# A change to a kernel

A Trainium2 kernel in raw Bass. Each change is traced through the code before it is run; then its result is given, and at the end why.

## The inputs

From the reference program:

~~~python
D_MODEL = 1024
BATCH = 1
SEQ = 256
DEPTH = 2
GRID_W = 64
CTX_LEN = 256
CHUNK = 64
GLA_HEADS = 4
GLA_DK = 64
GLA_DV = 128
GLA_GATE_RANK = 16
GLA_GATE_TAU = 16.0
ATT_Q_HEADS = 8
ATT_KV_HEADS = 2
ATT_HEAD_DIM = 64
ATT_GROUP = ATT_Q_HEADS // ATT_KV_HEADS
ROPE_AXIS_DIM = ATT_HEAD_DIM // 2
ROPE_THETA = 10000.0
Q_BLOCK = 128
HGRN_HEADS = 8
HGRN_DF = 128
HGRN_DV = D_MODEL // HGRN_HEADS
D_FF = ((8 * D_MODEL + 3 * 256 - 1) // (3 * 256)) * 256
EVEN_SIZES = (GLA_HEADS * GLA_DK, GLA_HEADS * GLA_DK, GLA_HEADS * GLA_DV, GLA_HEADS * GLA_DV, 2 * GLA_GATE_RANK,
              ATT_Q_HEADS * ATT_HEAD_DIM, ATT_KV_HEADS * ATT_HEAD_DIM, ATT_KV_HEADS * ATT_HEAD_DIM)
ODD_SIZES = (HGRN_HEADS * HGRN_DF,) * 3 + (HGRN_HEADS * HGRN_DV,) * 2
EVEN_MIX = GLA_HEADS * GLA_DV + ATT_Q_HEADS * ATT_HEAD_DIM
ODD_MIX = HGRN_HEADS * HGRN_DV
N_EVEN = (DEPTH + 1) // 2
N_ODD = DEPTH // 2
EPS = 1e-6
ADA_CHUNKS = 6
H_A = 8
Q_LORA = 256
KV_LORA = 128
NOPE_DIM = 64
def setup_inputs(seed=0):
    out = dict(first_inputs(seed))
    for name, value in second_inputs(seed + 1).items():
        if name != "x":
            out[name + "_2"] = value
    return out
def setup_inputs(seed=0):
    import zlib
    import numpy as np
    out = dict(_drawn_inputs(seed))
    spreads = {}
    factors = {'norm_post_mix': 3.748,
     'norm_pre_ffn': 3.39,
     'norm_post_ffn': 4.23,
     'gla_b_gate': 8.0,
     'gla_out_norm': 5.585,
     'att_q_norm': 8.0,
     'att_k_norm': 8.0,
     'hgrn_lower_bounds': 8.0,
     'hgrn_out_norm': 6.597,
     'norm1_g_2': 8.0,
     'norm2_g_2': 6.705,
     'mla_q_norm_g_2': 8.0,
     'mla_w_uq_2': 4.082,
     'mla_kv_norm_g_2': 8.0,
     'mla_qn_g_2': 8.0,
     'mla_kn_g_2': 8.0,
     's5_a_re_f_2': 64.0,
     's5_a_im_f_2': 59.496,
     's5_b_re_f_2': 64.0,
     's5_b_im_f_2': 64.0,
     's5_c_re_f_2': 64.0,
     's5_c_im_f_2': 64.0,
     's5_log_dt_f_2': 64.0,
     's5_a_re_b_2': 64.0,
     's5_a_im_b_2': 59.832,
     's5_b_re_b_2': 64.0,
     's5_b_im_b_2': 64.0,
     's5_c_re_b_2': 64.0,
     's5_c_im_b_2': 64.0,
     's5_log_dt_b_2': 64.0}
    for name, (base, spread) in spreads.items():
        noise = np.random.default_rng([zlib.crc32(name.encode()), seed]).standard_normal(out[name].shape)
        drawn = base * np.exp(spread * noise) if base else spread * noise
        out[name] = jnp.asarray(drawn.astype(out[name].dtype))
    for name, factor in factors.items():
        out[name] = (out[name] * factor).astype(out[name].dtype)
    return out
~~~

## The kernel

This version passes the check below. Parts that the changes do not touch are left out, as marked.

~~~python
from contextlib import ExitStack
import itertools
import math
import numpy as np
import concourse.bass as bass
from concourse import mybir
F32 = mybir.dt.float32
F32R = mybir.dt.float32r
U8 = mybir.dt.uint8
ALU = mybir.AluOpType
ACT = mybir.ActivationFunctionType
AX = mybir.AxisListType
D = 1024
KT = 8
T = 512
TC = 256
# ... lines 17 to 22 left out
    at = 0
# ... lines 24 to 39 left out
    at = 0
# ... lines 41 to 47 left out
    early, at = at, stay
# ... lines 49 to 53 left out
NSTAY, NEARLY, NLATE = _cst_layout()
NCST = NSTAY + 3200
# ... lines 56 to 59 left out
    def then_inc(self, sem, step):
        return self
BLANK = Blank()
class Events:
    def __init__(self, nc, ctx):
        self.nc, self.ctx = nc, ctx
        self.sems, self.n, self.at, self.bank, self.ends = {}, {}, {}, {}, {}
# ... lines 67 to 71 left out
    def up(self, name, key, step):
# ... lines 73 to 79 left out
class Engine:
    def __init__(self, p, name, e, core=None, stage="start"):
        self.p, self.E, self.name, self.e, self.stage = p, p.E, name, e, stage
        self.core = {"seen": {}, "table": None, "turn": {}, "free": {}, "frees": {}} if core is None else core
        self.kind = stage.split(".")[-1]
        self.own = None
    def on(self, stage):
        return type(self)(self.p, self.name, self.e, self.core, stage)
    def sig(self, *key, bank=None):
        name = f"{self.kind}_{self.name}"
        n = self.E.up(name, (self.stage,) + key if key else None, 1)
        self.own = (name, n)
        if self.E.counting:
            self.E.ends[self.stage, self.name] = (name, n)
        if bank is not None:
            self.E.bank[(self.stage,) + key] = bank
        return self.E.sem(name), 1
    def wait_ge(self, *key, of=None):
        key = (of or self.stage,) + key if key else None
        if key is None:
            if self.own is not None:
                self._wait(*self.own)
            return None
        if key in self.E.at or not self.E.counting:
            self._wait(*self.E.at[key])
        return self.p.ps[self.E.bank[key]] if key in self.E.bank else None
# ... lines 106 to 110 left out
    def fence(self, *stages):
        for (stage, _), (name, n) in list(self.E.ends.items()):
            if stage in stages and not self.E.counting:
                self._wait(name, n)
        self.core["free"], self.core["turn"] = {}, {}
    def clear(self):
        self.core["free"], self.core["turn"] = {}, {}
class Pe(Engine):
    def mm(self, out, w, x, start, stop):
        if self.e is None:
            return BLANK
        return self.e.matmul(out, w, x, start=start, stop=stop, skip_group_check=True)
# ... lines 123 to 126 left out
    def tr(self, out, a):
        if self.e is None:
            return BLANK
        return self.e.transpose(out, a, self.p.c("ident"))
# ... lines 131 to 141 left out
class Vec(Engine):
    def tt(self, out, a, b, op):
        return BLANK if self.e is None else self.e.tensor_tensor(out, a, b, op)
    def mul(self, out, a, b):
        return self.tt(out, a, b, ALU.mult)
# ... lines 147 to 150 left out
    def ts(self, out, a, s1, op0, s2=None, op1=None):
        if self.e is None:
            return BLANK
        return self.e.tensor_scalar(out, a, s1, None, op0) if op1 is None else self.e.tensor_scalar(out, a, s1, s2, op0, op1)
    def stt(self, out, a, s, b, op0, op1):
        return BLANK if self.e is None else self.e.scalar_tensor_tensor(out=out, in0=a, scalar=s, in1=b, op0=op0, op1=op1)
# ... lines 157 to 164 left out
    def scan(self, out, a, b, op=ALU.add):
# ... lines 166 to 175 left out
    def act(self, out, a, func, scale=1.0, bias=0.0, accum=None):
        self.table(func)
        if self.e is None:
            return BLANK
        if accum is None:
            return self.e.activation(out, a, func, bias=bias, scale=scale)
        return self.e.activation(out, a, func, bias=bias, scale=scale, accum_out=accum)
    def copy(self, out, a, scale=None):
        if self.e is None:
            return BLANK
        return self.e.activation(out, a, ACT.Copy) if scale is None else self.e.activation(out, a, ACT.Copy, scale=scale)
# ... lines 187 to 215 left out
        self.X = sb("X", [128, KT, T])
        self.H = sb("H", [128, KT, T])
# ... lines 218 to 221 left out
        self.RS = sb("RS", [128, T])
# ... lines 223 to 234 left out
        self.PS = ctx.enter_context(nc.psum_tensor("ps", [128, 8, 512], F32))
        self.ps = [self.PS[:, i, :] for i in range(8)]
# ... lines 237 to 240 left out
    def v(self, name, i=0, n=1):
        a, _ = VEC[name]
        return self.vec[:, a + i:a + i + n]
    def c(self, name, n=None, p0=0, p1=128):
        a, w = CST[name]
        return self.cst[p0:p1, a:a + (w if n is None else n)]
# ... lines 247 to 266 left out
    def __init__(self, room, at=0, end=None):
        self.room, self.at, self.end = room, at, end
# ... lines 269 to 287 left out
    def act(self, act):
        act = act.on(self.name)
        act.wait_ge("vec")
        act.act(self.e, self.src, ACT.Exp, scale=-1.0).then_inc(*act.sig("exp"))
# ... lines 292 to 306 left out
class Mods:
    def __init__(self, p, n, W, bias, blk, l, pre, post, pre2, post2, pause, bufs, more_bufs=None, kn=2):
# ... lines 309 to 311 left out
        self.bias = VEC[bias][0] + 48 * l
        self.M, self.CO = p.MM[n % 2], p.COS[n % 2]
        self.loads = 3 * self.nq
        self.at = [bufs[g % len(bufs)] if g < 4 or more_bufs is None else more_bufs[g % len(more_bufs)] for g in range(self.loads)]
# ... lines 316 to 331 left out
    def wait_co(self, e, j):
        e.wait_ge("co", of=self.name(self.rows[j][0]))
# ... lines 334 to 371 left out
    def act(self, act, parts=(0, 1, 2)):
        for r in parts:
            for _ in range((self.nq - 1) * (1 + self.pause) + 1):
                yield
            self.copy_act(act, r)
            for _ in range(self.pause):
                yield
            yield
            yield
            yield
    def cols_dve(self, dve, r):
        p, M, e = self.p, self.M, dve.on(self.name(r))
        e.wait_ge("turned")
# ... lines 385 to 390 left out
        for j, (part, idx, name, one) in enumerate(self.rows):
# ... lines 392 to 406 left out
class Norm:
    def __init__(self, p, stage, n0, j, shift, mods, x=None, context=None, two=False):
        self.p, self.stage, self.n0, self.j, self.shift, self.mods = p, stage, n0, j, shift, mods
        self.x, self.bank = x, 6 if x is None else 0 if x[0] != "odd.res" else 3
        self.context, self.two = context, two
        self.s0 = n0 if context is None else TC
        self.first = p.room(11264, T)
    def coeffs(self, t, w):
        return self.mods.CO[:, self.j, w, t:t + 1], self.mods.M[:, 8 * self.shift + t, w:w + 1]
    def pe(self, pe):
        p, a = self.p, self.s0
        pe.vacant(self.bank)
        for t in range(1, KT, 2) if self.two else range(KT):
            pe.wait_ge("two" if self.two else "sq", t)
# ... lines 421 to 424 left out
    def pool(self, pool):
        if self.two:
            for t in range(1, KT, 2):
                pool.wait_ge("sq", t)
                a, b = self.p.H[:, t - 1, self.n0:T], self.p.H[:, t, self.n0:T]
                pool.add(a, a, b).then_inc(*pool.sig("two", t))
    def context_act(self, act):
        p, act = self.p, act.on(self.stage)
        act.wait_ge(*self.context[1:], of=self.context[0])
        for t in range(KT):
            act.act(p.H[:, t, 0:TC], p.X[:, t, 0:TC], ACT.Square).then_inc(*act.sig("csq", t))
# ... lines 436 to 442 left out
    def context_root(self, act, ps):
        p, act = self.p, act.on(self.stage)
        act.wait_ge("csum")
        act.act(p.RS[:, 0:TC], ps[:, TC:T], ACT.Ln, scale=1.0 / D, bias=p.eps()).then_inc(*act.sig("clnsum"))
        act.wait_ge("clnsum")
        act.act(p.RS[:, 0:TC], p.RS[:, 0:TC], ACT.Exp, scale=-0.5).then_inc(*act.sig("crstd"))
    def head_act(self, act, meanwhile=None):
        p, a, rs = self.p, self.s0, self.p.RS[:, self.s0 - self.n0:T - self.n0]
        for t in range(KT):
            if self.x is not None:
                act.wait_ge(*self.x[1:], t, of=self.x[0])
            act.act(p.H[:, t, a:T], p.X[:, t, a:T], ACT.Square).then_inc(*act.sig("sq", t))
# ... lines 455 to 457 left out
        act.act(rs, p.ps[self.bank][:, 0:T - a], ACT.Ln, scale=1.0 / D, bias=p.eps()).then_inc(*act.sig("lnsum"))
        act.wait_ge()
        act.act(rs, rs, ACT.Exp, scale=-0.5).then_inc(*act.sig("rstd"))
    def act_shift(self, act, t):
        p, n0 = self.p, self.n0
        act.wait_ge("xn", t)
        for w, a, b in halves(n0):
            sc, sh = self.coeffs(t, w)
            i = act.act(p.H[:, t, a:b], p.H[:, t, a:b], ACT.Identity, scale=sc, bias=sh)
        i.then_inc(*act.sig("h", t))
# ... lines 468 to 478 left out
    def dve_one(self, dve, t):
        p, n0, n = self.p, self.n0, T - self.n0
        dve.mul(p.H[:, t, n0:T], p.X[:, t, n0:T], p.RS[:, 0:n]).then_inc(*dve.sig("xn", t))
    def dve_shift(self, dve, t):
        p, n0 = self.p, self.n0
        self.mods.wait_co(dve, self.j)
        dve.wait_ge("xn", t)
        for w, a, b in halves(n0):
            sc, sh = self.coeffs(t, w)
            i = dve.ts(p.H[:, t, a:b], p.H[:, t, a:b], sc, ALU.mult, sh, ALU.add)
        i.then_inc(*dve.sig("h", t))
# ... lines 490 to 493 left out
    def act_part(self, act, k):
        p, n0, n = self.p, self.n0, T - self.n0
        act.wait_ge("h", k)
        act.copy(p.HP[:, 0, k, 0:n], p.H[:, k, n0:T]).then_inc(*act.sig("hi", k))
    def dve_part(self, dve, k):
# ... lines 499 to 501 left out
        dve.sub(p.HP[:, 1, k, 0:n], p.H[:, k, n0:T], p.HP[:, 0, k, 0:n].bitcast(F32)).then_inc(*dve.sig("hp", k))
    def flow_act(self, act, pieces):
# ... lines 504 to 506 left out
        for t in range(KT):
            if t == 0:
                act.wait_ge("xn", 0)
                for w, a, b in halves(self.n0):
                    sc, sh = self.coeffs(0, w)
# ... lines 512 to 519 left out
    def flow_dve(self, dve, pieces):
# ... lines 521 to 523 left out
        for t in range(KT):
            if t == 0:
                dve.mul(self.first[:, 0:T - n0], p.X[:, 0, n0:T], p.RS[:, 0:T - n0]).then_inc(*dve.sig("xn", 0))
                self.mods.wait_co(dve, self.j)
                dve.wait_ge("xn", 0)
                for w, a, b in halves(n0):
                    sc, sh = self.coeffs(0, w)
                    i = dve.ts(p.H[:, 0, a:b], self.first[:, a - n0:b - n0], sc, ALU.mult, sh, ALU.add)
                i.then_inc(*dve.sig("h", 0))
                continue
            self.dve_one(dve, t)
            if t % 2 == 0:
                self.dve_shift(dve, t)
            if t:
                self.dve_part(dve, t - 1)
            if t == 2:
                pieces.norm_dve(dve, 1)
# ... lines 541 to 546 stand in the diff
        self.groups = ((0, 1), (2, 3), (4, 5), (6, 7)) if down.add else ((0, 1, 2, 3, 4, 5), (6, 7))
        self.bank = 0 if down.banks is None else 4
        self.late = 6 if n0 == 0 else 8
        self.context = None
    def pe(self, pe):
# ... lines 552 to 556 left out
        for g, group in enumerate(self.groups):
            pe.wait_ge("added", group[-1])
            i = pe.mm(p.ps[self.bank][:, 0:n], p.c("ones"), self.sq[:, group[0], 0:n], g == 0, g == len(self.groups) - 1)
# ... lines 560 to 569 left out
    def gate_act(self, act, t):
# ... lines 571 to 573 left out
        y, Y = self.src_of(t), self.down.Y
# ... lines 575 to 578 left out
    def gate_dve(self, dve, t):
        self.mods.wait_co(dve, self.j)
        dve.wait_ge("sq", t)
        y, Y = self.src_of(t), self.down.Y
# ... lines 583 to 586 left out
    def act(self, act):
        p, n0, n, act = self.p, self.n0, T - self.n0, act.on(self.name)
        for t in range(KT):
            if self.down.add:
                act.wait_ge("y", t)
            else:
                act.wait_ge("sum", self.down.c, t, of=self.src)
            act.act(self.sq[:, t, 0:n], self.src_of(t), ACT.Square).then_inc(*act.sig("sq", t))
        for t in range(4, self.late):
            self.gate_act(act, t)
        act.wait_ge("sumsq")
        rs = p.RS[:, n0:T]
        act.act(rs, p.ps[self.bank][:, 0:n], ACT.Ln, scale=1.0 / D, bias=p.eps()).then_inc(*act.sig("lnsum"))
        act.wait_ge("lnsum")
        act.act(rs, rs, ACT.Exp, scale=-0.5).then_inc(*act.sig("rstd"))
        for t in range(self.late, KT):
            self.gate_act(act, t)
        if self.context is not None:
            self.context.context_root(act, p.ps[self.bank])
# ... lines 606 to 613 left out
    def block(self, e, t):
        p, n0, Y = self.p, self.n0, self.down.Y
        e.wait_ge("rstd")
        e.wait_ge("gated", t)
        e.mul(Y[:, t, :], Y[:, t, :], p.RS[:, n0:T]).then_inc(*e.sig("yn", t))
        e.wait_ge("yn", t)
        e.add(p.X[:, t, n0:T], p.X[:, t, n0:T], Y[:, t, :]).then_inc(*e.sig("x", t))
    def dve(self, dve):
        n, Y, dve = T - self.n0, self.down.Y, dve.on(self.name)
# ... lines 623 to 625 left out
        for t in range(KT):
            if self.down.add:
                ps = dve.wait_ge("sum", self.down.c, t, of=self.src)[:, 0:n]
                dve.add(Y[:, t, :], ps, Y[:, t, :]).then_inc(*dve.sig("y", t))
# ... lines 630 to 637 left out
class Pieces:
# ... lines 639 to 657 left out
    def act_part(self, act, x):
        if x < len(self.list):
# ... lines 660 to 663 left out
            elif self.prior is not None:
                act.wait_ge("used", max(y for y in range(len(self.prior.list)) if y % 4 == x), of=self.prior.name)
# ... lines 666 to 703 left out
def out_loads(W, order):
    def load(ks):
        part = lambda i: lambda s: s[:, 1024 * i:1024 * i + 1024]
# ... lines 707 to 762 left out
        for a, (kind, c0, m, at, _) in enumerate(blocks):
# ... lines 764 to 812 left out
        b, ps = e.take()
# ... lines 814 to 817 left out
    def act(self, e):
        u = self.u
        ps = e.wait_ge("out", u, 0)
        for g in range(2):
            for h in range(2):
                i = e.copy(self.keys[64 * h:64 * h + 64, g, :], ps[64 * g:64 * g + 64, :])
        i.then_inc(*e.sig("taken", u, 0))
        ps = e.wait_ge("out", u, 1)
        e.copy(self.wide, ps[:, :]).then_inc(*e.sig("taken", u, 1))
        ps = e.wait_ge("out", u, 2)
        e.copy(self.z, ps[:, :]).then_inc(*e.sig("taken", u, 2))
    def turned_act(self, e):
        ps = e.wait_ge("turned")
        e.copy(self.values.rearrange("p j x -> p (j x)"), ps[:, :]).then_inc(*e.sig("values"))
class Down:
    def __init__(self, p, c, kt, n, x, bufs, Y, add=False, last=False, resid=None, banks=None):
        self.p, self.c, self.kt, self.n, self.x, self.bufs, self.Y, self.add, self.last, self.resid = p, c, kt, n, x, bufs, Y, add, last, resid
# ... lines 835 to 839 left out
    def row_pe(self, pe, k, y, ts=tuple(range(KT))):
# ... lines 841 to 878 left out
    def act(self, act, ahead, ready, beside=()):
        beside = iter(beside)
        for k in range(self.kt):
            next(ahead)
            self.act_part(act, k + 3, ready)
            next(beside, None)
        self.end_act(act)
# ... lines 886 to 917 left out
class OutProj:
    def __init__(self, p, n, W, MIX, n0, norm, mods, order, ready, prior=None, free=None, banks=None):
# ... lines 920 to 940 left out
    def row_pe(self, pe, k):
        ts = tuple(range(KT)) if k or self.down.banks else (3, 4, 5, 0, 1, 2, 6, 7)
# ... lines 943 to 948 left out
    def act(self, act, x0, k0):
        for k in range(KT):
            self.some_act(act, [k] if k >= x0 else [], [k] if k >= k0 else [])
        self.down.end_act(act.on(self.name))
        if self.resid:
            self.resid.act(act)
# ... lines 955 to 960 left out
class Swiglu:
    def __init__(self, p, l, n0, x, mods, prep=None):
        self.p, self.name, self.x, self.n0, self.n, self.prep = p, f"ffn{l}.up", x, n0, T - n0, prep
# ... lines 964 to 970 left out
        Y = p.H[:, :, n0:T]
# ... lines 972 to 981 left out
        self.norm = Norm(p, self.name, n0, 2, 3, mods, x)
# ... lines 983 to 1006 left out
    def act(self, act):
        n, e = self.n, act.on(self.name)
        self.norm.flow_act(e, self.pieces)
        ahead = self.pieces.act_ahead(e)
        for c, (a, b) in enumerate(self.parts):
            ready = lambda e, k, a=a: e.wait_ge("taken", (a + k) // 2, 2 * (k % 2) + 1)
            for g in range(a // 2, b // 2):
                for _ in range(4):
                    next(ahead)
                if g == b // 2 - 1:
                    self.downs[c].begin_act(e, ready)
                for m in range(2):
                    ps = e.wait_ge("out", g, 2 * m)
                    if g:
                        e.wait_ge("taken", g - 1, 2 * m + 1)
                    e.act(self.tmp[m], ps[:, 0:n], ACT.Silu).then_inc(*e.sig("taken", g, 2 * m))
            self.downs[c].act(e, ahead, ready, self.end_act(act) if self.down.c == c else ())
        self.resid.act(act)
# ... lines 1025 to 1054 left out
    def __init__(self, p, l, n0, x, mods, prep=None):
        self.p, self.name, self.x, self.n0, self.n, self.prep = p, f"mlp{l}.up", x, n0, T - n0, prep
# ... lines 1057 to 1070 left out
        self.norm = Norm(p, self.name, n0, 2, 3, mods, x, two=n0 == 0)
# ... lines 1072 to 1090 left out
    def act(self, act):
        n, e = self.n, act.on(self.name)
        self.norm.flow_act(e, self.pieces)
        ahead = self.pieces.act_ahead(e)
        for c, (a, b) in enumerate(self.parts):
            ready = lambda e, k, a=a: e.wait_ge("squared", a + k)
            for g in range(a // 4, b // 4):
                for _ in range(4):
                    next(ahead)
                if g == b // 4 - 1:
                    self.downs[c].begin_act(e, ready)
                if c and g == a // 4:
                    e.wait_ge("xp", c - 1, self.downs[c - 1].kt - 1)
                for m in range(4):
                    ps = e.wait_ge("out", g, m)
                    e.act(self.G[:, 4 * g + m - a, :], ps[:, 0:n], ACT.Relu).then_inc(*e.sig("taken", g, m))
            self.downs[c].act(e, ahead, ready)
# ... lines 1108 to 1131 left out
    def __init__(self, p, name, loads, mods, outs, x=None, context=None):
        self.p, self.name, self.outs, self.early = p, name, outs, x is None
        self.pieces = Pieces(p, name, loads)
        self.norm = Norm(p, name, 0, 0, 0, mods, x, context)
# ... lines 1136 to 1153 left out
    def act(self, e):
        if self.early:
            self.norm.mods.wait_co(e, self.norm.j)
            for t in range(KT):
                if t % 2 == 1:
                    self.norm.act_shift(e, t)
                if t in self.FIRST:
                    self.pieces.act_part(e, self.FIRST.index(t))
                self.norm.act_part(e, t)
        else:
            self.norm.flow_act(e, self.pieces)
        ahead = self.pieces.act_ahead(e)
        small = None
        for u, (kind, outs) in enumerate(self.outs):
            for _ in range(4):
                next(ahead)
            if kind == "small":
                small = outs
                small.act(e)
                continue
            if small is not None and u == small.u + 1:
                small.turned_act(e)
            for a, out in enumerate(outs):
                ps = e.wait_ge("out", u, a)
                if kind == "narrow":
                    rows, _, m, at, dst = out
                    i = e.copy(dst, ps[:, 0:m] if rows == "tokens" else ps[at:m, :])
                else:
                    dst, func, scale = out
                    i = e.act(dst, ps[:, :], func, scale=scale)
                i.then_inc(*e.sig("taken", u, a))
# ... lines 1185 to 1202 left out
class Levels:
    def __init__(self, p, tag, before, q, ks, F, c0, nc, scale, heads, bufs, lo, hi, ready):
        self.p, self.tag, self.before, self.q, self.ks, self.F, self.c0, self.nc = p, tag, before, q, ks, F, c0, nc
        self.scale, self.heads, self.bufs, self.lo, self.hi, self.ready = scale, heads, bufs, lo, hi, ready
# ... lines 1207 to 1219 left out
    def products_pe(self, pe, m):
        nc, tag = self.nc, self.tag
        E, U, V = self.bufs[m % 2]
# ... lines 1223 to 1241 left out
    def decay_act(self, act, n):
        E = self.bufs[n % 2][0]
        act.wait_ge("split", self.tag, n)
        act.act(E, E, ACT.Exp, scale=self.scale).then_inc(*act.sig("E", self.tag, n))
    def act(self, act):
        for n in range(self.N + 2):
            if n < self.N:
                self.decay_act(act, n)
            yield
    def keys_pool(self, pool, m):
        tag, nc, c0, nz = self.tag, self.nc, self.c0, self.N
        E, U, V = self.bufs[m % 2]
# ... lines 1254 to 1287 left out
    def split_dve(self, dve, n):
        tag, nc, c0, nz = self.tag, self.nc, self.c0, self.N
        L = LEVELS[n]
        E = self.bufs[n % 2][0]
# ... lines 1292 to 1297 left out
        F = self.F
        both = lambda x, step, w: bass.AP(x.tensor, x.offset, [list(x.ap[0]), [step, 2], [2 * L, 64 * nc // L], w])
# ... lines 1300 to 1304 left out
    def queries_dve(self, dve, m):
        E, U, V = self.bufs[m % 2]
# ... lines 1307 to 1328 left out
class Across:
    def __init__(self, p, tag, before, q, ks, F, q0, nq, scale, W, Q, heads, chunks, lo, hi):
        self.p, self.tag, self.before, self.q, self.ks, self.F, self.q0, self.nq = p, tag, before, q, ks, F, q0, nq
        self.scale, self.W, self.Q, self.heads, self.chunks, self.lo, self.hi = scale, W, Q, heads, chunks, lo, hi
# ... lines 1333 to 1375 left out
    def groups(self, h):
        pb, sz = self.heads[h][0:2]
        K = lambda s, j: self.W[s][pb:pb + sz, 128 * j:128 * j + 128]
        X = lambda s, j: self.W[2 + s][pb:pb + sz, j, :]
# ... lines 1380 to 1389 left out
        for a, part in enumerate(self.groups(h)):
# ... lines 1391 to 1399 left out
        for a, part in enumerate(self.groups(h)):
# ... lines 1401 to 1406 left out
class Folded(Levels):
# ... lines 1408 to 1417 left out
        b, ps = pe.take(self.lo, self.hi)
# ... lines 1419 to 1428 left out
        b, ps = pe.take(self.lo, self.hi)
# ... lines 1430 to 1434 left out
    def decay_act(self, act, n):
        E = self.buf(n)
        act.wait_ge("split", self.tag, n)
        act.act(E, E, ACT.Exp).then_inc(*act.sig("E", self.tag, n))
    def split_dve(self, dve, n):
        tag, nc, c0 = self.tag, self.nc, self.c0
        L, E, F, K = LEVELS[n], self.buf(n), self.F, self.K
# ... lines 1442 to 1445 left out
        both = lambda x, step, w: bass.AP(x.tensor, x.offset, [list(x.ap[0]), [step, 2], [2 * L, 64 * nc // L], w])
# ... lines 1447 to 1452 left out
    def queries_dve(self, dve, m):
        E = self.buf(m)
# ... lines 1455 to 1493 left out
        b, ps = pe.take(self.lo, self.hi) if self.hi else (self.lo, self.p.ps[self.lo])
# ... lines 1495 to 1497 left out
    def act(self, act, *key):
        self.square(act, *key)
        self.root(act)
    def square(self, act, *key):
        ps = act.wait_ge(*key)
# ... lines 1503 to 1505 left out
        ps = act.wait_ge("osum", self.tag)
        act.act(r, ps[:, self.sums], ACT.Ln, scale=1.0 / 128, bias=self.p.eps()).then_inc(*act.sig("oln", self.tag))
        act.wait_ge()
        act.act(r, r, ACT.Exp, scale=-0.5).then_inc(*act.sig("or", self.tag))
    def dve(self, dve, *key):
        ps = dve.wait_ge(*key)
# ... lines 1512 to 1522 left out
        b, ps = pe.take(self.lo, self.hi)
# ... lines 1524 to 1529 left out
        ps = act.wait_ge("hsum", self.tag)
# ... lines 1531 to 1533 left out
    def act(self, act):
        self.square(act)
        self.root(act)
# ... lines 1537 to 1545 left out
        b, ps = pe.take(self.lo, self.hi)
# ... lines 1547 to 1550 left out
        ps = dve.wait_ge("rot", self.tag)
# ... lines 1552 to 1558 left out
        self.p, self.tag, self.units, self.scale, self.st = p, tag, units, scale, st
# ... lines 1560 to 1656 left out
class Even:
    LAG = 4
    def __init__(self, p, mods, next_mods, before, params):
        self.p, self.mods, self.more, self.before, self.params = p, mods, next_mods, before, params
        io = p.io
        W = io["even_w_in"][0]
# ... lines 1663 to 1685 left out
        self.F = [low(2, 4, 128) for _ in range(2)]
# ... lines 1687 to 1705 left out
        spare = Place(lambda at, *shape: shaped(p.cst, at, NCST, shape), NEARLY)
# ... lines 1707 to 1904 left out
    def act(self, act):
        e = act.on("even.in")
        e.fence(*self.before)
        self.proj.act(e)
        act.fence("even.in")
        g, a, A = act.on("even.gla"), act.on("even.att"), self.attend
        for s in range(self.steps):
            t, t1, t2, n, n1 = self.unit(s), self.unit(s - 1), self.unit(s - 2), self.item(s), self.item(s - 1)
            mods, r, k = self.late_mods(s)
            if k == 3:
                mods.copy_act(act, r)
            if n is not None:
                self.square_act(a, n)
            if n1 is not None:
                self.root_act(a, n1)
            self.gates_act(g, s)
            if t1 is not None:
                A.copy_one(a, t1, 0)
            if t is not None:
                A.exps(a, t)
            if t2 is not None:
                A.gather(a, t2)
            if self.halving(s):
                m, h = self.halving(s)
                self.levels[m].decay_act(g, h)
            self.linear_act(g, s)
            if t1 is not None:
                A.copy_one(a, t1, 1)
            if s >= self.steps - 3:
                self.out.some_act(act, *self.EARLY[s - self.steps + 3])
        self.out.act(act, 3, 5)
# ... lines 1936 to 1978 left out
class Odd:
    def __init__(self, p, mods, next_mods, before):
        self.p, self.mods, self.more, self.before = p, mods, next_mods, before
        W = self.W = p.io["odd_w_in"][0]
        self.norm = Norm(p, "odd.in", 0, 0, 0, mods, ("ffn0.res", "x"))
# ... lines 1984 to 2112 left out
        e, S = act.on("odd.proj"), self.sets[h % 2]
# ... lines 2114 to 2137 left out
        p, e, S = self.p, dve.on("odd.proj"), self.sets[h % 2]
# ... lines 2139 to 2172 left out
        b, ps = e.take(6, 7)
# ... lines 2174 to 2220 left out
    def pe(self, pe):
# ... lines 2222 to 2226 left out
        more = self.more.pe(pe)
# ... lines 2228 to 2236 left out
    def act(self, act):
        e = act.on("odd.in")
        self.norm.flow_act(e, self.pieces)
        ahead = self.pieces.act_ahead(e)
        for u in range(2):
            for _ in range(4):
                next(ahead)
            for a in range(4):
                ps = e.wait_ge("out", u, a)
                e.copy(self.V[:, 4 * u:4 * u + 4, a, :], ps[:, :].rearrange("p (h x) -> p h x", h=4)).then_inc(*e.sig("taken", u, a))
        e.wait_ge("lbmax")
        e.act(self.ex, self.ex, ACT.Exp).then_inc(*e.sig("lbexp"))
        more = self.more.act(act)
        together(self.pieces_act(ahead), self.project_act(act, 0))
        for h in range(8):
            together(*([self.pieces_act(ahead)] if h < 7 else []), self.out_act(act, h), self.mix_act(act, h),
                     self.cross_act(act, h), self.read_act(act, h - 1), *([self.project_act(act, h + 1)] if h < 7 else []), steps(more, 11))
        together(self.read_act(act, 7), more)
        self.out.act(act, 10, 7)
    def dve(self, dve):
# ... lines 2257 to 2262 left out
        more = self.more.dve(dve)
# ... lines 2264 to 2271 left out
class Mla:
    LAG = 5
    def __init__(self, p, mods, next_mods, before):
        self.p, self.mods, self.more, self.before = p, mods, next_mods, before
        io = p.io
        W = io["w_in_2"][0]
# ... lines 2278 to 2317 left out
        self.F, self.Rv = p.H[:, 7, :], p.H[:, 3, :]
# ... lines 2319 to 2708 left out
    def act(self, act):
        e = act.on("params.prep")
        e.wait_ge("ldt")
        e.act(self.dt, self.ldt[:, 2], ACT.Exp).then_inc(*e.sig("dt"))
        e.wait_ge("re")
        e.act(self.mag, self.re, ACT.Exp).then_inc(*e.sig("mag"))
        e.act(self.out[:, :, 512:544], self.re, ACT.Exp, scale=4.0).then_inc(*e.sig("r4"))
        e.wait_ge("th")
        e.act(self.s, self.th, ACT.Sin).then_inc(*e.sig("sin"))
        e.act(self.x, self.th, ACT.Abs).then_inc(*e.sig("abs"))
        e.wait_ge("quarter")
        e.act(self.c, self.x, ACT.Sin).then_inc(*e.sig("cos"))
# ... lines 2721 to 2805 left out
class S5Prepare:
# ... lines 2807 to 2837 left out
    def load_half(self, e, fh, n):
        src = self.p.io["s5m"][self.d][2 * n:2 * n + 2, :, 16 * fh:16 * fh + 16, :]
        e.dma(self.src.rearrange("p (i q x) -> p i q x", i=2, q=16), src.rearrange("i p q x -> p i q x")).then_inc(*e.full("full_prep", "src", fh, n))
    def load_tables(self, e, fh):
        u = 2 * self.d + fh
        C, A = self.params.tabC, self.params.tabA
        e.dma(self.C.rearrange("p i q n -> p i (q n)"), C[:, :, 256 * u:256 * u + 256]).then_inc(*e.full("full_tabc", "C", fh))
        e.dma(self.A.rearrange("p i q n -> p i (q n)"), A[:, :, 128 * u:128 * u + 128]).then_inc(*e.full("full_taba", "A", fh))
    def store(self, e, fh, what, n):
# ... lines 2847 to 2853 left out
        e.wait_ge("block", fh, what)
        e.dma(to, self.out[n % 2].rearrange("p (i n) -> p i n", i=2)).then_inc(*e.full(f"full_out{n % 2}", "stored", n))
    def transfers(self, e):
        at = self.ends()[0]
        yield 0
        e.wait_ge("stored", of="params.prep")
# ... lines 2860 to 2886 left out
    def work(self, e):
# ... lines 2888 to 2892 left out
        for fh in range(2):
            for what in self.ORDER:
# ... lines 2895 to 2900 left out
                if kind == "W":
                    e.wait_ge("src", fh, 0)
                    todo = cmul(e, [fj(half(out, i)) for i in range(2)], self.pw(64 * (3 - k), fh), src, t)
                elif kind == "P":
                    e.wait_ge("C", fh)
                    e.wait_ge("A", fh)
# ... lines 2907 to 2910 left out
                elif k == 0:
                    e.wait_ge("src", fh, 1)
# ... lines 2913 to 2920 left out
                e.E.at[e.stage, "block", fh, what] = e.own
                n += 1
                yield
    def conjugate(self, e, out):
        im = self.src[:, 512:1024]
        e.wait_ge()
        e.ts(im, im, -1.0, ALU.mult).then_inc(*e.sig())
        e.wait_ge()
        e.copy(out, self.src).then_inc(*e.sig())
        yield
# ... lines 2931 to 2940 stand in the diff
        self.LWflat = [p.slots[3][:, 0:2048], spare(2048)]
        cst = spare(1024)
# ... lines 2943 to 2948 stand in the diff
        self.V = [place(2, 2048) for _ in range(2)]
        self.T1, self.T2 = place(2048), place(2048)
        self.r4 = p.RW[:, 0:64].rearrange("p (d q) -> p d q", d=2)
        last = place(1024)
        self.W, self.W3 = p.slots[0][:, 0:3072], [cst, p.slots[0][:, 3072:4096], last]
        self.Pf = [p.slots[1 + i] for i in range(2)]
        self.LW = [z.rearrange("p (f t x) -> p f t x", f=4, t=4) for z in self.LWflat]
        self.Y = p.slots[3][:, 2048:4096].rearrange("p (f n) -> p f n", f=8)
# ... lines 2957 to 2960 left out
        self.pieces = Pieces(p, "s5.glu", [self.glu_load(g) for g in range(4)], (1, 2, 0, 3))
        self.pieces.free = self.place_free
        self.then = None
    def glu_load(self, g):
        W = self.p.io["s5_w_glu_2"][0]
        view = lambda h: lambda s: s[:, 2048 * h:2048 * h + 2048].rearrange("p (k n) -> p k n", k=KT)
        return 4096, [(view(h), W[:, c:c + 256].rearrange("(k p) n -> p k n", p=128)) for h, c in ((0, D + 256 * g), (1, 256 * g))]
    def place_free(self, e, x):
        e.wait_ge("y", 2, 3, of="s5.scan")
        e.wait_ge("bu", 3, 3, 1, of="s5.scan")
# ... lines 2971 to 2977 left out
    def Wt(self, u, s, i, f):
        buf, at = (self.W3[u % 3], 0) if s == 3 else (self.W, 1024 * s)
        return buf[:, at + 512 * i + 128 * f:at + 512 * i + 128 * f + 128]
    def sp(self, sp):
# ... lines 2982 to 2984 left out
        def load_W(u):
            if u == 0:
                e.slot_free(0)
            else:
                e.wait_ge("turned", u - 1, 2, 1)
            e.dma(self.W, params.W[u][:, 0:3072]).then_inc(*e.full("full_slot0", "W", u))
            if u == 3:
                e.wait_ge("turned", 0, 3, 1)
# ... lines 2993 to 3004 left out
        def load_last_CA():
            e.wait_ge("turned", 3, 2, 1)
# ... lines 3007 to 3025 left out
        for s, key in enumerate((("y", 3, 3), ("scanned", 2), ("scanned", 3))):
            e.slot_until(s, ("s5.scan", key))
        e.slot_until(3, ("s5.glu", ("g", 7)))
        self.pieces.sp(sp.on("s5.glu"))
    def turn_pe(self, e, u):
        e.wait_ge("W", u)
        for i in range(2):
            for s in range(4):
                if s == 3:
# ... lines 3035 to 3041 stand in the diff
        if u:
            e.wait_ge("bu", u - 1, 3, 1)
        for i in range(2):
            for s in range(4):
                ps = e.wait_ge("turned", u, s, i)
                e.copy(self.Wb[:, :, s, i, :], ps[:, :].rearrange("p (f x) -> p f x", f=4)).then_inc(*e.sig("Wb", u, s, i))
                yield
    def inputs_pe(self, e, u):
        d, fh = divmod(u, 2)
        U = self.p.H
        for i in range(2):
            e.wait_ge("Wb", u, 3, i)
            bs = [e.take(4 * i, 4 * i + 4) for j in range(4)]
            for f in range(4):
# ... lines 3056 to 3067 stand in the diff
                            m.then_inc(*e.sig("bu", u, j, i, bank=b))
                            e.until(b, "V", u, j, i)
    def inputs_act(self, e, u):
# ... lines 3071 to 3076 left out
    def scan_dve(self, e, u):
        d, fh = divmod(u, 2)
# ... lines 3079 to 3094 left out
        e.copy(v3(Vi), self.r4[:, d, 16 * fh:16 * fh + 16].unsqueeze(2).broadcast_to([128, 16, 128])).then_inc(*e.sig())
# ... lines 3096 to 3099 left out
        e.scan(Vr, Vi, T1).then_inc(*e.sig())
        e.wait_ge()
        e.scan(T1, Vi, T2).then_inc(*e.sig())
# ... lines 3103 to 3111 left out
    def response_pe(self, e, u):
        fh = u % 2
        e.wait_ge("CA", u)
        e.wait_ge("W3", u)
        for f in range(4):
            b, ps = e.take(0, 4)
# ... lines 3118 to 3128 stand in the diff
        if u >= 2:
            e.wait_ge("y", u - 2, 3)
        else:
            e.wait_ge("LW0", u)
        for f in range(4):
            ps = e.wait_ge("resp", u, f)
            for j in range(4):
                js = slice(32 * j, 32 * j + 32)
                i = e.copy(self.LW[u % 2][js, f, :, js], ps[js, 0:128].rearrange("p (t x) -> p t x", x=32))
            i.then_inc(*e.sig("LW", u, f))
    def outputs_pe(self, e, u):
        d, fh = divmod(u, 2)
        U = self.p.H
        for k in range(KT):
            e.wait_ge("h", k, of="s5.in")
        XX = [self.v3(self.V[u % 2][:, 1, :]), self.v3(self.V[u % 2][:, 0, :])]
        outs = []
# ... lines 3146 to 3153 stand in the diff
            for tau in range(1 - d, 4):
                e.mm(o[:, tau:4, :], self.LW[u % 2][:, f, tau, :], lat[:, 0:4 - tau, :], tau == 1 - d, False)
        e.wait_ge("scanned", u)
        for f, (b, o) in enumerate(outs):
            for s in range(4):
                for i in range(2):
                    for j in range(4):
                        q = 4 * j + f
                        m = e.mm(o[32 * j:32 * j + 32, s, :], self.CA[u // 3][i][s + 1][:, j, f, :], XX[i][:, q, 63:127], False, s == 3 and i == 1)
            m.then_inc(*e.sig("y", u, f, bank=b))
            e.until(b, "Y", u, f)
    def collect_act(self, e, u):
        if u == 2:
            e.wait_ge("y", 2, 3)
        for f in range(4):
            o = e.wait_ge("y", u, f)[:, 0:256]
            if u == 2:
                e.copy(self.Y2[:, f, :], o).then_inc(*e.sig("Y", u, f))
# ... lines 3172 to 3189 stand in the diff
            if u == 3:
                e.E.at[e.stage, "all", F] = e.E.at[e.stage, "Y", u, f]
    def pe(self, pe):
        p, e = self.p, pe.on("s5.in")
        self.norm.pe(e)
        self.turn_pe(pe.on("s5.scan"), 0)
        e = pe.on("s5.scan")
        for step in self.ORDER:
            what, u = step.split()
            if what == "turn":
                self.turn_pe(e, int(u))
            elif what == "inputs":
                self.inputs_pe(e, int(u))
            elif what == "response":
# ... lines 3204 to 3225 left out
    def act(self, act):
# ... lines 3227 to 3235 left out
        for step in self.ORDER:
            what, u = step.split()
# ... lines 3238 to 3247 left out
        for f in range(8):
            e.wait_ge("all", f, of="s5.scan")
            e.act(self.G[:, f, :], self.Y[:, f, :], ACT.Gelu_apprx_tanh).then_inc(*e.sig("g", f))
# ... lines 3251 to 3266 left out
    def dve(self, dve):
        p, e = self.p, dve.on("s5.scan")
        e.fence("1.prep")
        for u in range(2):
            e.fill(self.LWflat[u]).then_inc(*e.sig("LW0", u))
        self.norm.dve(dve.on("s5.in"))
        g = dve.on("s5.glu")
        for step in self.ORDER:
# ... lines 3275 to 3282 stand in the diff
                for k in range(4):
                    self.glu_dve(g, k)
                self.pieces.dve_part(g, 0)
# ... lines 3286 to 3291 left out
        for g in range(4):
            for y in range(4 * g, 4 * g + 4):
                self.pieces.dve_part(e, y + 3)
            for x in (2 * g, 2 * g + 1):
                ps = e.wait_ge("za", x)
                e.wait_ge("sg", x)
                e.mul(self.O[:, x, :], ps[:, 0:TC], self.sgm[x % 2]).then_inc(*e.sig("o", x))
                e.wait_ge("o", x)
                X = p.X[:, x, TC:T]
# ... lines 3301 to 3306 stand in the diff
    def __init__(self, p, mods, even, params):
        self.start, self.mods, self.norm, self.params = Start(p), mods, even.proj.norm, params
    def sp(self, sp):
# ... lines 3310 to 3314 left out
    def pe(self, pe):
        self.start.pe(pe)
        self.norm.pe(pe.on(self.norm.stage))
        together(self.mods.pe(pe, (0,)))
    def act(self, act):
        self.start.act(act)
        self.params.act(act)
        act.on(Start.name).wait_ge("x")
        self.norm.head_act(act.on(self.norm.stage))
        together(self.mods.act(act, (0,)))
# ... lines 3325 to 3332 left out
class Last:
    def __init__(self, p, before):
        self.p, self.before = p, before
    def sp(self, sp):
        e = sp.on("end.store")
        for a in range(0, KT, 2):
            e.wait_ge("y", 0, a + 1, of=self.before)
            e.dma(self.p.io["outX"][:, a:a + 2], self.p.X[:, a:a + 2, TC:T]).then_inc(*e.full("stored", "out", a))
# ... lines 3341 to 3465 left out
def program(nc, p):
# ... lines 3467 to 3487 left out
    _, _, ffn0, odd, ffn1, mla, mlp0, s5, mlp1 = stages
# ... lines 3489 to 3533 left out
~~~

## The check

Each version is built for the chip and then run in the instruction-level simulator with its race detector on. The run must end, and the outputs must be finite and agree with the reference within bounds. A version can fail by a data race, a semaphore race, a deadlock, NaN or inf, wrong values, a read of memory that it has not written, or a refusal by the build. The simulator fills memory that was never written with NaN and refuses most reads of bytes that still belong to an earlier tile.

## Change 1, to the kernel above

~~~diff
--- before.py
+++ after.py
@@ -541,6 +541,31 @@
             if t == 4:
                 pieces.norm_dve(dve, 2)
         self.dve_part(dve, KT - 1)
+class ByFour(Norm):
+    @staticmethod
+    def turned(x):
+        return x.rearrange("p (n s) -> p s n", s=4)
+    def part(self, t, w):
+        return self.p.H[:, t, :].rearrange("p (s g n) -> p s g n", s=4, g=2)[:, :, 1 - w]
+    def dve_one(self, dve, t):
+        p = self.p
+        h = p.H[:, t, :].rearrange("p (s n) -> p s n", s=4)
+        dve.mul(h, self.turned(p.X[:, t, :]), self.turned(p.RS[:, :])).then_inc(*dve.sig("xn", t))
+    def act_shift(self, act, t):
+        act.wait_ge("xn", t)
+        for w in range(2):
+            sc, sh = self.coeffs(t, w)
+            h = self.part(t, w)
+            i = act.act(h, h, ACT.Identity, scale=sc, bias=sh)
+        i.then_inc(*act.sig("h", t))
+    def dve_shift(self, dve, t):
+        self.mods.wait_co(dve, self.j)
+        dve.wait_ge("xn", t)
+        for w in range(2):
+            sc, sh = self.coeffs(t, w)
+            h = self.part(t, w)
+            i = dve.ts(h, h, sc, ALU.mult, sh, ALU.add)
+        i.then_inc(*dve.sig("h", t))
 class Resid:
     def __init__(self, p, name, down, src, n0, j, mods, sq):
         self.p, self.name, self.down, self.src, self.n0, self.j, self.mods, self.sq = p, name, down, src, n0, j, mods, sq
@@ -2931,10 +2956,10 @@
 class S5:
     ORDER = ("inputs 0", "response 0", "turn 1", "inputs 1", "turn 2", "scan 0", "outputs 0", "collect 0",
              "inputs 2", "response 1", "turn 3", "scan 1", "outputs 1", "collect 1", "inputs 3", "response 2", "response 3", "scan 2",
-             "outputs 2", "collect 2", "skip 3", "scan 3", "add 2", "outputs 3", "collect 3")
+             "outputs 2", "collect 2", "scan 3", "add 2", "outputs 3", "collect 3")
     def __init__(self, p, mods, before, params):
         self.p, self.mods, self.before, self.params = p, mods, before, params
-        self.norm = Norm(p, "s5.in", 0, 0, 0, mods, ("mlp0.up", "y", 1), two=True)
+        self.norm = ByFour(p, "s5.in", 0, 0, 0, mods, ("mlp0.up", "y", 1), two=True)
         spare = Place(lambda at, *shape: shaped(p.cst, at, NCST, shape), 256)
         place = Place(p.room)
         self.CAflat = place(5120)
@@ -2943,6 +2968,7 @@
         one, four = (lambda z, k=k: z.rearrange("p (k j f x) -> p k j f x", k=k, j=4, f=4) for k in (1, 4))
         self.CA4 = [[self.CAflat[:, 2560 * i:2560 * i + 2048] for i in range(2)], [p.slots[0][:, 2048 * i:2048 * i + 2048] for i in range(2)]]
         self.CA1 = [[self.CAflat[:, 2560 * i + 2048:2560 * i + 2560] for i in range(2)], [spare(512), p.RS[:, :]]]
+        self.skip = spare(8, 32)
         self.CA = [[[four(a)[:, k] for k in range(4)] + [one(b)[:, 0]] for a, b in zip(*two)] for two in zip(self.CA4, self.CA1)]
         self.CAv = [[four(a) for a in two] for two in self.CA4]
         self.Wb = place(4, 4, 2, 128)
@@ -3035,7 +3061,7 @@
                     e.wait_ge("W3", u)
                 b, ps = e.take(*(0, 4) if u else (4, 8))
                 for f in range(4):
-                    m = e.mm(ps[:, 128 * f:128 * f + 128], self.Wt(u, s, i, f), self.p.c("ident"), True, True)
+                    m = e.tr(ps[:, 128 * f:128 * f + 128], self.Wt(u, s, i, f))
                 m.then_inc(*e.sig("turned", u, s, i, bank=b))
                 e.until(b, "Wb", u, s, i)
     def turn_act(self, e, u):
@@ -3056,12 +3082,11 @@
                 e.wait_ge("h", 4 * fh + f, of="s5.in")
                 for s in range(4):
                     for j, (b, ps) in enumerate(bs):
-                        v = U[32 * j:32 * j + 32, 4 * fh + f, :]
+                        r = s if d == 0 else 3 - s
+                        v = U[32 * j:32 * j + 32, 4 * fh + f, 128 * r:128 * r + 128]
                         o = ps[:, 128 * f:128 * f + 128]
-                        if d == 0:
-                            v = v.rearrange("p (n s) -> p n s", s=4)[:, :, s]
-                        else:
-                            v = v.rearrange("p (g n) -> p g n", g=2)[:, :, 255 - s::-4]
+                        if d == 1:
+                            v = v.rearrange("p (g n) -> p g n", g=2)[:, :, ::-1]
                             o = o.rearrange("p (g n) -> p g n", g=2)
                         m = e.mm(o, self.Wb[32 * j:32 * j + 32, f, s, i, :], v, s == 0, s == 3)
                         if f == 3 and s == 3:
@@ -3118,11 +3143,12 @@
             for i in range(2):
                 for j in range(4):
                     m = e.mm(ps[32 * j:32 * j + 32, 0:128].rearrange("p (t x) -> p t x", x=32), self.Wt(u, 3, i, f)[:, 32 * j:32 * j + 32],
-                             self.CAv[u // 3][i][:, :, j, f, :], i == 0, i == 1 and u < 2)
-            if u >= 2:
-                for j in range(4):
-                    js = slice(32 * j, 32 * j + 32)
-                    m = e.mm(ps[js, 0:32], self.p.c("ident")[js, js], self.LW[u % 2][js, f, 0, js], False, True)
+                             self.CAv[u // 3][i][:, :, j, f, :], i == 0, False)
+            for j in range(4):
+                js = slice(32 * j, 32 * j + 32)
+                e.wait_ge("skip", j)
+                more = self.skip[js, 4 * fh + f, :] if u < 2 else self.LW[u % 2][js, f, 0, js]
+                m = e.mm(ps[js, 0:32], self.p.c("ident")[js, js], more, False, True)
             m.then_inc(*e.sig("resp", u, f, bank=b))
             e.until(b, "LW", u, f)
     def response_act(self, e, u):
@@ -3146,8 +3172,8 @@
         for f in range(4):
             F = 4 * fh + f
             b, ps = e.take(4, 8)
-            lat = U[:, F, TC:T] if d == 0 else U[:, F, T - 1:TC - 1:-1]
-            lat = lat.rearrange("p (n s) -> p s n", s=4)
+            lat = U[:, F, :].rearrange("p (s n) -> p s n", s=4)
+            lat = lat[:, :, 64:128] if d == 0 else lat[:, ::-1, 127:63:-1]
             o = ps[:, 0:256].rearrange("p (s n) -> p s n", s=4)
             outs.append((b, o))
             e.wait_ge("LW", u, f)
@@ -3172,18 +3198,21 @@
             else:
                 yf = self.Y[:, 4 * u + f, :]
                 e.copy(yf.rearrange("p (n s) -> p s n", s=4), o.rearrange("p (s n) -> p s n", s=4)).then_inc(*e.sig("Y", u, f))
-    def skip_dve(self, e):
-        for f in range(8):
-            e.wait_ge("Y", f // 4, f % 4)
-            e.wait_ge("h", f, of="s5.in")
-            e.stt(self.Y[:, f, :], self.p.H[:, f, TC:T], self.p.v("s5d", f), self.Y[:, f, :], ALU.mult, ALU.add).then_inc(*e.sig("skip", f))
+    def skip_pool(self, e):
+        e.wait_ge("squared", 31, of="mlp0.up")
+        for j in range(4):
+            js = slice(32 * j, 32 * j + 32)
+            e.wait_ge()
+            one = self.p.c("ident")[js, js].unsqueeze(1).broadcast_to([32, 8, 32])
+            d = self.p.v("s5d", 0, 8)[js].unsqueeze(2).broadcast_to([32, 8, 32])
+            e.mul(self.skip[js], one, d).then_inc(*e.sig("skip", j))
     def collect_dve(self, e, u):
         for f in range(4):
             F = 4 * (u - 2) + f
             o = self.Y2[:, f, :] if u == 2 else e.wait_ge("y", u, f)[:, 0:256]
             if u == 2:
                 e.wait_ge("Y", u, f)
-            e.wait_ge("skip", F)
+            e.wait_ge("Y", F // 4, F % 4)
             yv = self.Y[:, F, 255::-1].rearrange("p (n s) -> p s n", s=4)
             i = e.add(yv, o.rearrange("p (s n) -> p s n", s=4), yv)
             i.then_inc(*e.sig("all", F) if u == 2 else e.sig("Y", u, f))
@@ -3275,8 +3304,6 @@
             what, u = step.split()
             if what == "scan":
                 self.scan_dve(e, int(u))
-            elif what == "skip":
-                self.skip_dve(e)
             elif what == "add" or what == "collect" and int(u) == 3:
                 self.collect_dve(e, int(u))
             if what == "add":
@@ -3301,6 +3328,9 @@
                 e.stt(X, self.O[:, x, :], self.mods.CO[:, 1, 0, x:x + 1], X, ALU.mult, ALU.add).then_inc(*e.sig("x", x))
         self.then.dve_first(dve)
     def pool(self, pool):
+        e = pool.on("s5.scan")
+        e.fence("1.prep")
+        self.skip_pool(e)
         self.norm.pool(pool.on("s5.in"))
         pool.on("s5.in").fence(*self.before)
 class First:
~~~

### Trace

1. The hunks, in order.
- H1: new class `ByFour(Norm)`; `dve_one`, `act_shift` and `dve_shift` write `H[:, t, :]` in a permuted column order; keys `xn`, `h`.
- H2: `ORDER` loses "skip 3"; `S5.norm` becomes `ByFour`.
- H3: `self.skip = spare(8, 32)`, 256 floats per partition of `p.cst`.
- H4: `turn_pe` uses `e.tr` in place of a matmul by `ident`; same banks and keys.
- H5: `inputs_pe` reads `U` (= `p.H`) in 128-column blocks.
- H6: `response_pe` now issues the four `ident` matmuls of each f for every u, waits on `skip` j, reads `self.skip` for u < 2.
- H7: `outputs_pe` views `lat` in the new layout.
- H8: `skip_dve` replaced by `skip_pool`; `collect_dve` waits on `Y` in place of `skip`.
- H9: `dve` loses the "skip" branch.
- H10: `pool` fences "1.prep" and calls `skip_pool` before `norm.pool`.

2. H1, layout. `turned` gives element (s, n) = token 4n+s, so column 128s+n of H holds token 4n+s, n in 0..127. Context tokens 0..255 have n < 64, latent tokens n ≥ 64. `part` splits 512 as s=4, g=2, n=64, so g=0 is context and g=1 latent, and it picks g = 1−w. Is w=0 the latent half? The body of `halves` is left out; the printed `CO[:, 1, 0, x:x + 1]` applied to `X[:, x, TC:T]` uses w=0 for latent, which matches g=1. X and RS pass through the same `turned`, so each token keeps its own rstd. The `act_shift` and `dve_shift` waits are those of `Norm`. All operands start on partition 0, fp32, two free dims.

3. H1, coverage. S5 calls `self.norm.dve(...)`, whose body is left out; `flow_dve`, which writes H[:, 0] directly, is not called in the printed S5 lines. The squares in H are overwritten after `rstd` as before, over the same 512 columns.

4. H5, d=0: r=s, columns 128s..128s+127, tokens 4n+s. The old view `[:, :, s]` gave tokens 4n+s. Equal. d=1: old, per half g, position 255−s−4k. New, r=3−s, reversed m=63−k: token 4(64g+63−k)+3−s = 256g+255−s−4k. For s=0, g=0, k=0: 255. For s=3, g=1, k=63: 256, old 256+255−3−252=256. Shapes [32,2,64] on both sides, so the hunk is an exact remap.

5. H7, d=0: `lat[:, :, 64:128]` (s, n) is token 256+4n+s, as in the old view. d=1: old 511−4n−s; new block 3−s, column 127−n: 4(127−n)+3−s = 511−4n−s. n=63, s=3 gives 256. `127:63:-1` has 64 entries, matching `o`. The steps are −128 and −1, inside the row.

6. H4. Old out = Wt.T @ ident, new `transpose(out, a, ident)`; both are the transpose of a 128×128 fp32 block. The Trainium skill, "PSUM — Partial Sum Buffer", states that transposes write the input dtype uncast and that four transposes packed in one bank are fine since nothing accumulates. `Wt` comes from slots, `cst` or `last`, which the old matmul already paired with fp32 `ident`. The signal stays on the last PE instruction, and matmuls finish in program order.

7. H6, accumulation. i=0, j=0..3: start=True, quadrant j, columns 0:128. Each clears only its own quadrant of the bank. i=1 accumulates. The new matmul has start False, partitions js, columns 0:32: bits set, so it adds. It runs on row tile j into quadrant j, the form u ≥ 2 already had; the four write different quadrants. `more` is [32, 32] on partitions js, the same start as `ident[js, js]`.

8. H6, mathematics. For u<2, tau=0 block gains diag(d) for feature tile 4fh+f. `response_act` copies it into `LW[u%2][js, f, 0, js]`. `outputs_pe` runs `range(1 - d, 4)`: for d=0 it starts at tau=1, so the tau=0 block is not used at u<2. Is the skip then lost? For u=2, 3 `more` is `LW[u % 2][js, f, 0, js]`, read before `response_act` overwrites it (`wait_ge("resp", u, f)`), and u%2 = fh, the same features. At d=1 tau=0 multiplies `lat[:, 0:4, :]` into the same positions, so d·h enters once, and `collect_dve` adds it to Y. The stop flags changed only; last_mm has no effect.

9. H3, space. `spare` starts at 256: 2048 (`LWflat[1]`), 1024 (`cst`), 512 (`CA1`) end at 3840, skip ends at 4096 if nothing else is taken. NCST = NSTAY+3200; the layout that gives NSTAY is left out, so NCST cannot be formed. `ident` is read while `spare` holds 256 upward, as before.

10. H8/H10, first write of `skip`. Who held cst[3840:4096] earlier? Pool fences "1.prep", the same fence DVE takes before filling `LWflat[1]` in `spare`, then waits `("squared", 31)` of "mlp0.up". With `ready` waiting on `squared` a+k and 32 hidden tiles plausible, 31 is the last index. Whether the mlp0 stage or late constants use those bytes after `squared` 31 is in lines left out. The region is written in full by four quadrants, [32, 8, 32] each, before PE reads behind `skip` j.

11. H8, the Pool instruction. `one` and `d` broadcast to [32,8,32] with step-0 free dims; both inputs and the output are SBUF, starting at partition 32j. The four muls write disjoint partitions. The keyless `e.wait_ge()` does nothing at j=0 (`own` is None on a new `on`) and waits for the previous mul afterwards, so increments of `scan_pool` arrive in order. Key ("s5.scan","skip",j) is signalled and awaited in the same stage; the old DVE key of that name is gone together with its only waiter.

12. Deadlock question. Pool blocks on "1.prep" ends and `squared` 31 before `norm.pool`. Pool's own mlp0 work precedes S5 in its stream, and both events belong to stages before "s5.in". PE waits on `skip` at "response 0", after `norm.pe`; `skip_pool` needs nothing from S5. No cycle follows.

13. Waits removed with `skip_dve`: `Y` (f//4, f%4), `h` f, and the `skip` signal. `collect_dve` now takes `Y` directly. u=2, f=0: F=0, `Y`(0,0); u=2, f=3: `Y`(0,3); u=3, f=0: F=4, `Y`(1,0); u=3, f=3: `Y`(1,3). These are the ACT copies that write `self.Y[:, 4u+f]`. `collect_dve` does not read H, so `h` is not needed. DVE's read of H is gone; the last H readers are PE matmuls, covered by `y` 3. Each Y[:, F] is touched once by DVE, removing the same-engine hazard that `skip` closed.

14. Weighing. The three index remaps agree with the old token order, the skip term reaches the output once through the tau=0 block, and each removed wait is replaced or unneeded. The riskiest new access is the Pool write to `self.skip` in reused `cst` bytes; `e.fence("1.prep")` and `e.wait_ge("squared", 31, of="mlp0.up")` order it after earlier users, and `e.wait_ge("skip", j)` orders its reader. Residual risk lies in space and operand checks that depend on unprinted lines. The version is expected to pass.

Verdict before the run: it passes the check (chance of passing: 72 in 100).

### Result

The version failed with a data race.

~~~text
RaceCondition: Serialization hazard (Pool instruction with Q7 core 0 reading SBUF partitions 96-111 then Pool instruction with Q7 core 6 reading SBUF partitions 96-111): the earlier instruction is Pool instruction #143 and engine Pool is only synchronized with Pool instructions through #142 when the current instruction issues; two Q7 cores both reading, or both writing, the same 16 SBUF partitions at the same time can corrupt data and hang the Pool engine (seen on trn2 hardware). Make the Pool engine wait for the earlier instruction's completion before it issues the current one.
Earlier instruction:
I-928 :  PL TensorTensor wait:S[scan_pool]>=3 out=[dt.float32@sb_cst_set+397056:[[4096, 32], [1, 256]]] in=[dt.float32@sb_cst_set+393312:[[4096, 32], [0, 8], [1, 32]], dt.float32@sb_vec_set+38013:[[392, 32], [1, 8], [0, 32]]] op=AluOpType.mult  update:S[scan_pool]++1
Current instruction:
I-930 :  PL TensorTensor wait:S[in_act]>=207 out=[dt.float32@sb_H_set:[[4096, 128], [1, 512]]] in=[dt.float32@sb_H_set:[[4096, 128], [1, 512]], dt.float32@sb_H_set+512:[[4096, 128], [1, 512]]] op=AluOpType.add  update:S[in_pool]++1
~~~

## Trying a fix

I-928 waits for `scan_pool` 3 and starts at offset 393312 = 96*4096 + 96, so it is the `j = 3` product in `skip_pool`. Q7 cores count from the operand's start partition: core 0 reads partitions 96-111. I-930 adds H blocks 0 and 1 on 128 partitions, the `t = 1` add of `Norm.pool`; there core 6 reads 96-111. It waits only for `in_act` 207. The change placed `skip_pool` before `norm.pool`, and its keyless wait stands before each product, so nothing waits for the last one, which is #143. A repair can make Pool wait for `scan_pool` 4. The end of `skip_pool` serves, since `e.own` still holds that count; `norm.pool` gets a new object whose `own` is None. No other printed Pool code changes its start partition.

~~~diff
--- before.py
+++ after.py
@@ -3207,4 +3207,5 @@
             d = self.p.v("s5d", 0, 8)[js].unsqueeze(2).broadcast_to([32, 8, 32])
             e.mul(self.skip[js], one, d).then_inc(*e.sig("skip", j))
+        e.wait_ge()
     def collect_dve(self, e, u):
         for f in range(4):
~~~

The added wait holds Pool until the fourth product completes, so core 6 of I-930 cannot overlap core 0 of I-928. It adds no increment and no space, and the product it waits for depends on nothing in "s5.in", so no deadlock follows. The `skip` output at column 3840 ends at 4096, the printed row length. What remains is a fault that the stopped run hid, in the new column order or the PE reads. Chance of passing: 88 in 100.

The patched version passed the check.

The pass confirms that the keyless wait removes the reported hazard and that no later fault in the check was hidden behind it; the patched version was not run on a chip. It cures the fault and gives up only the overlap of the fourth product with the first add. "nothing waits for the last one" is too wide: PE waits `e.wait_ge("skip", j)`, though no Pool instruction did. A Pool wait on `skip` 3 before `self.norm.pool` would also serve.

## Why change 1 failed

The deciding rule comes from the message: two Q7 cores that both read, or both write, the same 16 partitions must be ordered, even on different tensors. The Trainium skill, "GPSIMD Engine Reference", states that consecutive Pool instructions are no barrier between cores. Before the change the skip term ran on DVE, and the adds of `Norm.pool` all start at partition 0, so each core keeps its own partitions. The message reports corruption and hangs on trn2; no chip run is shown.

The trace in hindsight. Step 11 stopped too early. It rightly said "The four muls write disjoint partitions" and that `e.wait_ge()` "waits for the previous mul afterwards", then closed without looking at the Pool instruction after the last trip. Step 12 had the order, `skip_pool` "before `norm.pool`", but tested it only for deadlock. The waits between muls with disjoint outputs hinted that Pool work on shifted start partitions was being serialized. Step 14 picked the right instruction but checked only earlier users and the PE reader, and its conclusion that the version is expected to pass was false. Step 9's end at 4096 was right: the message's output offset is 96·4096 + 3840, so `skip` fills columns 3840 to 4095 of a 4096-float `cst` row. The patched version passed with the layout, transpose and accumulation hunks as they were, so the check found no fault in them.

To carry over. When Pool instructions start at different partitions, find the 16 partitions that each Q7 core reads and writes, counted from the operand's start. Where two different cores would both read, or both write, the same 16, even in different tensors, the later instruction must wait for the earlier one to complete; a wait at the head of a loop leaves the final trip uncovered.
